# Transformer layer: two gated FFNs around attention and a gated recurrence

A Trainium2 kernel in Tile, and a series of changes to it. Each change is traced through the code, then its result is given.

The kernel runs a whole layer for 512 tokens, multiplying weights and activations as pairs of a float32r high part and a remainder with three matmuls per product. Most FFN and gate products go through `Pairs` and `Halves`, which form seven products per block instead of eight; `Halves` combines them through the PSUM banks `bu`, `bx` and `bc` and the copies in `self.c`. Most large working tiles share the tag `slot` with `NSLOT = 42` buffers, and PSUM tiles share eight banks. `later` and `point` place side work between matmul groups, and the `hooks` lists do the same for the units of `Halves`. Tile derives all waits from the order in which the code writes and reads the tiles.

## The inputs

The reference program's inputs, by name, type and shape:

~~~text
x: float32 [1, 512, 1024]
ffn1_pre_g: float32 [1, 1024]
ffn1_w1: float32 [1, 1024, 2816]
ffn1_w3: float32 [1, 1024, 2816]
ffn1_w2: float32 [1, 2816, 1024]
ffn1_post_g: float32 [1, 1024]
mix_pre_g: float32 [1, 1024]
w_in: float32 [1, 1024, 3584]
conv_w: float32 [1, 4, 1024]
conv_b: float32 [1, 1024]
rg_a_w: float32 [1, 16, 64, 64]
rg_a_b: float32 [1, 1024]
rg_x_w: float32 [1, 16, 64, 64]
rg_x_b: float32 [1, 1024]
lru_lambda: float32 [1, 1024]
w_lru_out: float32 [1, 1024, 1024]
attn_sinks: float32 [1, 16]
rel_bias: float32 [32, 16]
w_attn_out: float32 [1, 1024, 1024]
w_gate: float32 [1, 1024, 2048]
b_gate: float32 [1, 2048]
w_o: float32 [1, 1024, 1024]
mix_post_g: float32 [1, 1024]
ffn2_pre_g: float32 [1, 1024]
ffn2_w1: float32 [1, 1024, 2816]
ffn2_w3: float32 [1, 1024, 2816]
ffn2_w2: float32 [1, 2816, 1024]
ffn2_post_g: float32 [1, 1024]
~~~

## The kernel

This version passes the check below. Parts that the changes do not touch are left out, as marked.

~~~python
from contextlib import ExitStack
import numpy as np
import concourse.bass as bass
import concourse.tile as tile
from concourse import mybir
from concourse._compat import with_exitstack
from concourse.masks import make_identity
F32 = mybir.dt.float32
F32R = mybir.dt.float32r
AF = mybir.ActivationFunctionType
ALU = mybir.AluOpType
P = 128
SEQ = 512
D = 1024
KT = D // P
D_FF = 2816
FT = D_FF // P
NT = SEQ // P
N_HEADS = 16
N_KV = 4
HD = 64
N_BUCKETS = 32
EPS = 1e-6
NEG = -1e30
NREL = 383
# ... lines 26 to 40 left out
def hybrid_layer(ctx: ExitStack, tc: tile.TileContext, a: dict, out: bass.AP):
    nc = tc.nc
    act, dve, pool, pe, sp = nc.scalar, nc.vector, nc.gpsimd, nc.tensor, nc.sync
    cp = ctx.enter_context(tc.tile_pool(name="cp", bufs=1))
    sm = ctx.enter_context(tc.tile_pool(name="sm", bufs=4))
    sb = ctx.enter_context(tc.tile_pool(name="sb", bufs=NSLOT))
    pp = ctx.enter_context(tc.tile_pool(name="pp", bufs=8, space=bass.MemoryType.PSUM))
    uid = [0]
    def slot(shape, dt=F32, name="s"):
        uid[0] += 1
        return sb.tile(shape, dt, tag="slot", name=f"{name}_{uid[0]}")
    def bank(name="ps"):
        uid[0] += 1
        return pp.tile([P, 512], F32, tag="ps", name=f"{name}_{uid[0]}")
    def small(w, name="m", bufs=4):
        uid[0] += 1
        return sm.tile([P, w], F32, tag=f"sm{w}", name=f"{name}_{uid[0]}", bufs={1: 11, 4: 12}.get(w, bufs))
    def f32(ap):
        return ap.bitcast(F32)
    ident = cp.tile([P, P], F32, name="ident")
    vec = cp.tile([P, V_N], F32, name="vec")
    chalf = cp.tile([P, KT], F32, name="chalf")
    cneg = cp.tile([P, KT], F32, name="cneg")
    bhalf = cp.tile([P, 4 * KT + 8], F32, name="bhalf")
    bxh = cp.tile([P, 2, KT], F32, name="bxh")
    veps = cp.tile([P, NT], F32, name="veps")
    cp.tile([P, 168], F32, name="gap")
    sm.tile([P, 240], F32, name="gap2", bufs=1)
    uT = cp.tile([P, 2, KT, SEQ], F32R, name="uT")
# ... lines 70 to 76 left out
    def want(name, tiles):
        order.extend((name, i) for i in tiles)
# ... lines 79 to 106 left out
    def dma_one(k):
        if k not in loaded:
            nm, i = order[k]
            if order[k] in BY_CAST:
                raws[k] = slot([P, D], F32R, name="whi")
                pool.dma_start(out=raws[k], in_=a[nm][i * P : (i + 1) * P, :])
            else:
                raws[k] = slot([P, D], name=f"raw_{nm}{i}")
                sp.dma_start(out=raws[k], in_=a[nm][i * P : (i + 1) * P, :])
            loaded.add(k)
    def dma_to(n):
        while st["dma"] < min(n, len(order)):
            dma_one(st["dma"])
            st["dma"] += 1
# ... lines 121 to 136 left out
    def split_to(n):
        while st["split"] < min(n, len(order)) and st["split"] not in paired:
# ... lines 139 to 153 left out
            st["split"] += 1
    def get(nm, i, ahead=2, rawahead=3):
        k = st["get"]
        assert order[k] == (nm, i), (order[k], nm, i)
        dma_to(k + 1 + ahead)
        split_to(k + 1 + ahead)
        dma_to(st["split"] + rawahead)
        st["get"] += 1
        return pairs.pop(k)
    due = []
    now = [0]
    def later(n, fn, rank=1):
        uid[0] += 1
        due.append((now[0] + n, rank, uid[0], fn))
    def point(flush=False):
        now[0] += 1
        while True:
            first = min((d[0] for d in due), default=None)
            if first is None or (first > now[0] and not flush):
                return
            item = min(d for d in due if d[0] == first) if flush else min((d for d in due if d[0] <= now[0]), key=lambda d: d[1:])
            due.remove(item)
            item[3]()
    def split2(hi, lo, src):
        act.activation(hi, src, AF.Copy)
        dve.tensor_tensor(out=lo, in0=src, in1=f32(hi), op=ALU.subtract)
    def mm_feat(ps, w, c0=0, c1=SEQ, xh=None, xl=None, ks=range(KT)):
        wh, wl = w
        for k in ks:
            s = slice(k * P, (k + 1) * P)
            h_ = uT[:, 0, k, c0:c1] if xh is None else xh[k][:, c0:c1]
            l_ = uT[:, 1, k, c0:c1] if xl is None else xl[k][:, c0:c1]
            pe.matmul(ps[:, c0:c1], wh[:, s], h_, start=k == 0 and c0 == 0, stop=False, skip_group_check=True)
            pe.matmul(ps[:, c0:c1], wl[:, s], h_, start=False, stop=False, skip_group_check=True)
            pe.matmul(ps[:, c0:c1], wh[:, s], l_, start=False, stop=k == KT - 1, skip_group_check=True)
            if c1 - c0 == SEQ and k % 4 == 3:
                point()
    def unit(nm, i, **kw):
        w = get(nm, i)
        ps = bank("f")
        mm_feat(ps, w, **kw)
        return ps
# ... lines 196 to 203 left out
    NEWT = -0.5 * D**0.5
    class Rstd2:
        def first(self, ss, eps=D * EPS):
            self.b, self.v, self.r, self.e, self.r2 = (small(1, x) for x in ("b", "v", "r", "e", "r2"))
            dve.tensor_scalar(out=self.b, in0=ss[:, 0:1], scalar1=eps, scalar2=None, op0=ALU.add)
        def root(self, ss):
            act.activation(self.r, ss[:, 1:2], AF.Abs_reciprocal_sqrt, bias=self.b)
            dve.tensor_scalar(out=self.v, in0=ss[:, 1:2], scalar1=self.b, scalar2=None, op0=ALU.add)
# ... lines 212 to 230 left out
    def waste():
        return rubbish[0] if rubbish else slot([P, D], name="junk")
    def post_norm(acc, t, gpost, scale, dst, after=None, last=False, eps=D * EPS, mid=None, part=None, ns=(0, 1)):
# ... lines 234 to 238 left out
        for j, n in enumerate(ns):
            c, x, o = cs[n], acc[n], part and part[n]
            if o is not None:
                if x is not None:
                    dve.tensor_tensor(out=o, in0=x, in1=o, op=ALU.add)
                x = o
# ... lines 245 to 278 left out
    def transpose_mm(hg):
        banks = []
        for half in range(2):
            ps = bank("tr")
            for k in range(4):
                kk = half * 4 + k
                pe.transpose(ps[:, k * P : (k + 1) * P], hg[:, kk * P : (kk + 1) * P], ident)
            banks.append(ps)
        return banks
    def transpose_out(banks, t, xf=None, parts=(0, 1)):
# ... lines 289 to 303 left out
    def tok_gemm(nm, xs, n, R, gpost_name, scale, gpre_name, first, x_to=None, xf=None, spill=False, then=None, eps=D * EPS, pre=None, at_=None):
        F = n - R
        acc = {}
        w = {}
        def accs(t):
            if t not in acc:
                acc[t] = [bank("acc"), bank("acc")]
            return acc[t]
        x_to = x_to or (lambda k: None)
        if not pre:
            both = min(2, F)
            for k in range(both):
                x_to(k + 1)
                w[k] = get(nm, k, ahead=both - k + 1)
            for tt in ((0, 1), (2, 3)):
                for k in range(both):
# ... lines 320 to 323 left out
            for k in range(both, F):
                x_to(k + 2)
                w[k] = get(nm, k, ahead=2 + (R - 2) * (k + 1) // F)
                for t in range(NT):
                    mm_tok(accs(t), xs[k], t, w[k], k == 0, False)
# ... lines 329 to 334 left out
        def vectors():
            g.extend((bcast(gpost_name), bcast(gpre_name)))
            if not pre:
                pool.tensor_scalar(out=g[1], in0=g[1], scalar1=NEWT, scalar2=None, op0=ALU.mult)
        def tails():
            for i, k in enumerate(tail):
                x_to(F + i + 1)
                w[k] = get(nm, k, ahead=max(0, len(tail) - 1 - i), rawahead=0 if pre else 2)
        def classical(t, n_):
            for k in tail:
                new = k == tail[0] and (t > 1 and n_ == 1 if pre else k == 0)
                mm_tok(accs(t), xs[k], t, w[k], new, k == tail[-1], (n_,), bool(pre))
        def norm(t, mid=None):
            us[t] = norms(acc[t], t, g[0], scale, g[1], spill, ep(t), mid, pre and pre.part(t), (1, 0) if pre and t > 1 else (0, 1))
        if pre:
            G = pre.G
            v_at, root_at, g_at, x_at = at_
            pre.hooks[v_at].append(vectors)
            pre.hooks[root_at].append(lambda: act.activation(small(1, "tiny"), vec[:, 0:1], AF.Abs_reciprocal_sqrt))
            pre.hooks[g_at].append(lambda: act.activation(g[1], g[1], AF.Copy, scale=NEWT))
            x0 = st["get"] + len(tail)
            for i, u in enumerate(x_at):
                pre.hooks[u].append(lambda i=i: dma_to(x0 + i + 1))
            def x_split(i):
                cast_split(x0 + i)
# ... lines 360 to 362 left out
            for t in range(2):
                acc[t] = [pre.bank["bc"][t], pre.bank["bx"][t]]
                for n_ in range(2):
                    classical(t, n_)
            pre.prep(5 * G + LEAD + 2)
            x_split(0)
            norm(0, lambda: x_split(1))
# ... lines 370 to 396 left out
        else:
            tails()
            vectors()
            split_to(st["get"] + len(first))
            dma_to(st["split"] + 2)
            for t in range(NT):
                for n_ in range(2):
# ... lines 404 to 415 left out
        def start(ks=range(KT)):
            i = len(bs)
            ws.append(get(*first[i], ahead=len(first) - 1 - i, rawahead=2))
            bs.append(bank("f"))
            if pre or i < len(first) - 1:
                mm_feat(bs[i], ws[i], 0, 256, ks=ks)
        def between():
            transpose_out(trs[t - 1], t - 1, parts=(0,))
            if not pre:
                transpose_xf(trs[t - 2], t - 2, xf, (0,))
        k0, k1 = range(KT // 2), range(KT // 2, KT)
# ... lines 427 to 448 left out
        if then:
            then()
        if not pre:
            mm_feat(bs[2], ws[2], 0, 256, ks=k0[1:])
            start()
# ... lines 454 to 469 left out
    def get_ahead():
        split_to(st["get"] + 2)
        dma_to(st["split"] + 3)
    def silu_mul(ps1, ps3, t=None, out=None):
        t = t or slot([P, 2, SEQ], name="sw")
# ... lines 475 to 478 left out
    class Hidden:
# ... lines 480 to 483 left out
        def place(self, f, own=None):
            if f in self.seq:
                return own
            g, odd, j = self.where[f]
            if g not in self.eo:
                if self.single[g]:
                    t = slot([P, 2, SEQ], name="hEO")
# ... lines 491 to 494 left out
        def to(self, n):
            while self.done < min(n, len(self.seq)) and self.seq[self.done] in self.f:
                k = self.seq[self.done]
                hT = slot([P, 2, SEQ], F32R, name="hT")
# ... lines 499 to 501 left out
        def __getitem__(self, k):
            return self.t[k]
    class Halves:
        OPERANDS = {"m1": ("b11", 0, 0), "m2": ("b21", 1, 0), "m5": ("b12", 0, 1), "m6": ("b22", 0, 0), "m7": ("b11", 0, 1),
                    "m3": ("b22", 1, 0), "m4": ("b21", 1, 1)}
        BANK = {"m1": "bu", "m6": "bu", "m7": "bu", "m4": "bu", "m5": "bx", "m3": "bx", "m2": "bc"}
        names = ("m1", "m5", "m2", "m6", "m3", "m7", "m4")
        ROOM = {"b11": (0, 0), "b12": (0, 1), "t4": (0, 1), "b22": (1, 0), "b21": (1, 1)}
        def __init__(self, nm, hid, hooks, gs, in_slots, fold=False, lead=None):
            self.fold, self.lead = fold, LEAD if lead is None else lead
            self.nm, self.hid, self.hooks, self.gs, self.in_slots = nm, hid, hooks, gs, in_slots
            self.G = G = len(gs)
            self.loads = [(b, i) for b in ("b11", "b21") for i in range(G)]
            self.cap = 7 * G
            self.again_at = self.names.index("m3") * G - 5
            self.parts = {}
            self.raw, self.ops, self.loaded, self.ready = {}, {}, 0, 0
# ... lines 519 to 524 left out
        def room(self, b, i):
            if len(self.gs[i]) == 2:
                return slot([P, 2, 512], name=f"raw_{self.nm}")
            key, j = (self.ROOM[b][0], i), self.ROOM[b][1]
            if key not in self.shared:
                self.shared[key] = slot([P, 2, 512], name=f"raw_{self.nm}")
            return self.shared[key][:, j : j + 1, :]
        def load(self, n):
            while self.loaded < min(n, len(self.loads)):
                b, i = self.loads[self.loaded]
                self.raw[b, i] = self.room(b, i)
                sp.dma_start(out=self.raw[b, i], in_=self.src(b, i))
                self.loaded += 1
        def x(self, i, odd, half):
            return self.hid.eo[i][odd][:, :, half * 256 : half * 256 + 256]
        def S(self, o, p, q, i, op=ALU.subtract):
            dve.tensor_tensor(out=self.x(i, *o), in0=self.x(i, *p), in1=self.x(i, *q), op=op)
# ... lines 542 to 545 left out
        def once(self, what, i):
            new = (what, i) not in self.did
            self.did.add((what, i))
            return new
        def t1(self, i):
            if self.once("t1", i):
                self.T("b12", "b11", i)
        def t2(self, i):
            if self.once("t2", i):
                self.T("b22", "b12", i)
        def t4(self, i):
            if self.once("t4", i):
                self.T("b21", "b22", i, "t4")
# ... lines 559 to 579 left out
        def sums(self, m, i):
            if m == "m1":
                self.t1(i)
                self.s1(i)
            elif m == "m5":
                self.t2(i)
                del self.raw["b12", i]
                self.S((0, 0), (0, 1), (0, 0), i)
            elif m == "m2":
                self.w7(i)
                self.S((1, 0), (1, 0), (0, 0), i)
                if ("t4", i) not in self.did:
                    self.raw.pop(("b21", i), None)
            elif m == "m6":
                self.S((0, 1), (1, 1), (0, 0), i)
                self.t4(i)
                del self.raw["b22", i]
                self.shared.pop((1, i), None)
            elif m == "m7":
                del self.raw["b11", i]
            elif m == "m4":
                del self.raw["b21", i]
                self.shared.pop((0, i), None)
        def prep(self, n, load=True):
            G = self.G
            while self.ready < min(n, self.cap):
                u = self.ready
                self.ready += 1
                m, i = self.names[u // G], u % G
                J = len(self.gs[i])
                if load:
                    self.load(max(G, u))
                b, odd, half = self.OPERANDS[m]
                own = u not in self.parts
                if not own:
                    hi, lo = self.parts.pop(u)
                else:
                    hi = slot([P, 2, 512], F32R, name="whi")
                    if J == 2:
                        lo = slot([P, 2, 512], F32R, name="wlo")
                    else:
                        hi, lo = hi[:, 0:1, :], hi[:, 1:2, :]
                if u < U_SLOTS or u >= self.in_slots:
                    xs = slot([P, 2, 2, 256], F32R, name="hx")
                else:
                    xs = uT[:, :, (u + 1) % 8, :].rearrange("p e (j c) -> p e j c", j=2)
                if own:
                    split2(hi, lo, self.again.pop(i) if m == "m3" else self.raw[b, i])
                split2(xs[:, 0, :J, :], xs[:, 1, :J, :], self.x(i, odd, half))
                self.ops[u] = hi, lo, xs
                if self.again_at <= u < self.again_at + G:
                    n = u - self.again_at
                    self.again[n] = slot([P, 2, 512], name=f"raw_{self.nm}")[:, : len(self.gs[n]), :]
                    sp.dma_start(out=self.again[n], in_=self.src("b22", n))
                self.sums(m, i)
        def unit(self, u, ts=(0, 1)):
            m, i = self.names[u // self.G], u % self.G
            key = self.BANK[m]
            start = key not in self.bank
            if start:
                self.bank[key] = [bank("hw") for _ in range(2)]
            hi, lo, xs = self.ops[u]
            if ts[-1] == 1:
                del self.ops[u]
            for j in range(len(self.gs[i])):
                for t in ts:
                    ps, c = self.bank[key][t], slice(t * P, (t + 1) * P)
                    pe.matmul(ps, xs[:, 0, j, c], hi[:, j, :], start=start and j == 0, stop=False, skip_group_check=True)
                    pe.matmul(ps, xs[:, 0, j, c], lo[:, j, :], start=False, stop=False, skip_group_check=True)
                    pe.matmul(ps, xs[:, 1, j, c], hi[:, j, :], start=False, stop=i == self.G - 1, skip_group_check=True)
        def out(self, m, ts):
            k, b = {"m1": ("q1", "bu"), "m5": ("q5", "bx"), "m6": ("u", "bu"), "m7": ("q5", "bu"), "m2": ("q1", "bc"), "m3": ("u", "bx")}[m]
            if m in ("m1", "m5", "m6"):
                self.c[k] = slot([P, 2, 512], name="hc")
            for t in ts:
                o, ps = self.c[k][:, t, :], self.bank[b][t]
                if m not in ("m1", "m5", "m6"):
                    dve.tensor_tensor(out=o if m == "m7" else ps, in0=ps, in1=o, op=ALU.add)
                else:
                    act.activation(o, ps, AF.Copy)
        def part(self, t):
            if t < 2 and self.fold:
                return None
            if t < 2:
                return [self.c["q1"][:, t, :], self.c["u"][:, t, :]]
            return [None, self.c["q5"][:, t - 2, :]]
        def step(self, u, ts=(0, 1)):
            self.prep(u + self.lead)
            for fn in self.hooks.get(u, ()):
                fn()
            self.unit(u, ts)
            m = self.names[u // self.G]
            if u % self.G == self.G - 1 and m in ("m1", "m5", "m6", "m7") + (("m2", "m3") if self.fold else ()):
                later(0, lambda: self.out(m, ts), 0)
            point()
    def blocks(nm, hid, pairs, late, h_src, gs, marks, in_slots, loads):
        hooks = {u: [] for u in range(7 * len(gs))}
        def tail_tile(n):
            hid.to(n + 1)
            split_to(st["get"] + n + 1)
        def h_back(t):
            h[t] = slot([P, D], name="h")
            sp.dma_start(out=h[t], in_=h_src(t))
        for at_, fn in zip(marks, (lambda n: dma_to(st["get"] + n + 1), tail_tile, h_back)):
            for n, u in enumerate(at_):
                hooks[u].append(lambda n=n, fn=fn: fn(n))
        half = Halves(nm, hid, hooks, gs, in_slots)
        pairs.more = lambda n: half.load(loads[n])
        ahead = lambda: half.prep(min(half.ready + 1, U_SLOTS))
        end = len(pairs.jobs) - 1
        late[end, 1], late[end, 2 if pairs.R is None else 3] = [ahead], [ahead]
        if pairs.R is None:
            late[end - 4, 1] = [lambda i=i: half.s1(i) for i in range(4)]
            late[end - 3, 1] = [lambda: half.load(3)]
            late[end - 2, 1] = [lambda i=i: half.t1(i) for i in range(2)]
            late[end - 1, 2] = [lambda: half.prep(1, False)]
            late[end, 1] = [lambda: half.t1(2)]
        else:
            late[5, 1].append(lambda: half.s1(0))
            late[9, 1].append(lambda: half.s1(1))
            late[13, 1] = [lambda: half.s1(2)]
            for i in (1, 2, 3):
                late.setdefault((end, i), []).insert(0, lambda i=i: half.t1(i - 1))
            late[end, 1].append(lambda: half.s1(3))
            for i in (3, 4):
                hooks[i - 3].append(lambda i=i: half.t1(i))
        pairs.run(ahead, late)
        return half
    def last_gemm(nm, hid, half, gpost_name, scale):
        G, gpost = half.G, []
        half.hooks[GPOST_AT].append(lambda: gpost.append(bcast(gpost_name)))
        half.hooks[3 * G].append(lambda: act.activation(small(1, "tiny"), veps[:, 0:1], AF.Abs_reciprocal_sqrt))
        for u in range(5 * G):
            half.step(u)
        acc = {t: [half.bank["bc"][t], half.bank["bx"][t]] for t in range(2)}
        def norm(t, ns, last=False):
            o = slot([P, D], name="o")
            def store(nn, c):
                sp.dma_start(out=out[t * P : (t + 1) * P, c], in_=o[:, c])
            post_norm(acc[t], t, gpost[0], scale * NEWT, o, store, last, part=half.part(t), ns=ns)
        half.prep(5 * G + LEAD + 4)
        norm(0, (0, 1))
        half.prep(7 * G)
# ... lines 723 to 733 left out
    QH = 4 * P
    def mm_s(wa, x, ps, more=False, mark=True):
        wh, wl = wa
        for k in range(4):
            s = slice(k * P, (k + 1) * P)
            xh, xl = x(0, k), x(1, k)
            first = k == 0 and not more
            pe.matmul(ps, wh[:, s], xh, start=first, stop=False, skip_group_check=True)
            pe.matmul(ps, wl[:, s], xh, start=False, stop=False, skip_group_check=True)
# ... lines 743 to 745 left out
    class Pairs:
# ... lines 747 to 752 left out
        def raws(self, m):
            k, more = self.k0 + 2 * len(self.jobs), max(0, m + 1 - len(self.jobs))
            dma_to(min(self.k0 + 2 * m + 2, k) + (0 if self.more else more))
            if self.more and more:
                self.more(more)
        def prep(self, m, i, eng=None):
            if m >= len(self.jobs) or (m, i) in self.ready:
                return
            self.ready.add((m, i))
            k = self.k0 + 2 * m
            if i == 0:
                if k not in loaded or k + 1 not in loaded:
                    self.raws(m)
                s12, s34 = slot([P, 2 * QH], name="S12"), slot([P, 2 * QH], name="S34")
                self.w[m] = {"r": (raws.pop(k), raws.pop(k + 1)), "s": (s12, s34)}
            W = self.w[m]
            (ra, rb), (s12, s34) = W["r"], W["s"]
            a11, a12, a21, a22 = ra[:, :QH], ra[:, QH:], rb[:, :QH], rb[:, QH:]
            def both(src, w=2 * QH):
                hi = slot([P, w], F32R, name="whi")
                lo = slot([P, w], F32R, name="wlo")
                split2(hi, lo, src)
                return hi, lo
            def halves(p, a, b):
                W[a] = p[0][:, :QH], p[1][:, :QH]
                W[b] = p[0][:, QH:], p[1][:, QH:]
            def sums34(e):
                e.tensor_tensor(out=s34[:, QH:], in0=a12, in1=s12[:, QH:], op=ALU.subtract)
                e.tensor_tensor(out=s34[:, :QH], in0=a11, in1=a21, op=ALU.subtract)
            if i == 0:
                e = eng or pool
                e.tensor_tensor(out=s12[:, :QH], in0=a21, in1=a22, op=ALU.add)
                e.tensor_tensor(out=s12[:, QH:], in0=s12[:, :QH], in1=a11, op=ALU.subtract)
                if self.R is None:
                    sums34(e)
            elif i == 1:
                halves(both(ra), "a11", "a12")
            elif i == 2:
                if self.R is not None:
                    sums34(dve)
                halves(both(s12), "s1", "s2")
            elif i == 3:
                halves(both(s34), "s3", "s4")
            elif i == 4:
                t = slot([P, 2, QH], F32R, name="w22")
                split2(t[:, 0, :], t[:, 1, :], a22)
                W["a22"] = t[:, 0, :], t[:, 1, :]
            if all((m, x) in self.ready for x in range(5)):
                del W["r"], W["s"]
        def run(self, tail, hooks={}):
            X = self.X
            assert st["get"] == st["split"] == self.k0, (st, self.k0)
            st["get"] = st["split"] = self.k0 + 2 * len(self.jobs)
            last = silu = lambda: None
            for n, (nm, f) in enumerate(self.jobs):
                W = self.w.pop(n)
# ... lines 809 to 821 left out
                at(2)
                if self.R is not None:
                    self.prep(n + 1, 1)
                silu = last() or silu
# ... lines 826 to 851 left out
                if n == len(self.jobs) - 1:
                    tail()
                    if self.R is not None:
                        tail()
                    c11()
                if not first:
                    c1 = self.c1[f]
                    to = self.hid.f
# ... lines 860 to 865 left out
                def last(W=W, bu=bu, c=c, f=f, first=first):
                    mm_s(W.pop("a22"), X["t4"], bu, True)
                    if first and self.R is not None:
                        act.activation(c[:, 1, :256], bu, AF.Copy)
                        dve.tensor_tensor(out=c, in0=c, in1=self.R, op=ALU.mult)
# ... lines 871 to 879 left out
    class GeluPairs(Pairs):
        def run(self, scans, yh, yl, tail, between):
            X, end = self.X, len(self.jobs) - 1
            assert st["get"] == st["split"] == self.k0, (st, self.k0)
            st["get"] = st["split"] = self.k0 + 2 * len(self.jobs)
            self.raws(2)
            last = mult = parts = lambda: None
            gelu = lambda v: act.activation(v, v, AF.Gelu_apprx_tanh)
            for n, (nm, f) in enumerate(self.jobs):
                W = self.w.pop(n)
# ... lines 890 to 929 left out
                def mult(c=c, f=f):
                    dve.tensor_tensor(out=c, in0=c, in1=scans[f // 2], op=ALU.mult)
                def parts(c=c):
                    yh.append(slot([P, 2, SEQ], F32R, name="yh"))
                    yl.append(slot([P, 2, SEQ], F32R, name="yl"))
                    split2(yh[-1], yl[-1], c)
            tail()
# ... lines 937 to 939 left out
    class GatePairs(Pairs):
        def run(self, gz, bias, tail):
            X, end = self.X, len(self.jobs) - 1
            assert st["get"] == st["split"] == self.k0, (st, self.k0)
            st["get"] = st["split"] = self.k0 + 2 * len(self.jobs)
            last = lambda: None
            for n, (nm, f) in enumerate(self.jobs):
                W = self.w[n]
# ... lines 948 to 951 left out
                def gate(ps, i, c0, c1, c=c, f=f):
                    act.activation(c[:, i, c0:c1], ps, AF.Tanh, scale=0.5, bias=bias(f + i))
# ... lines 954 to 991 left out
    NS = 3
    raw3 = [slot([P, D], name="raw_first") for _ in range(NS)]
    pair3 = [(slot([P, D], F32R, name="whi"), slot([P, D], F32R, name="wlo")) for _ in range(NS)]
    st["dma"] = st["split"] = st["get"] = NS
    xts = [slot([P, 2, SEQ], name="xt") for _ in range(KT // 2)]
    def load_x(k, q=sp):
        q.dma_start(out=xts[k // 2][:, k % 2, :], in_=a["xT"][k * P : (k + 1) * P, :])
# ... lines 999 to 1065 left out
    def t_split(n):
        X1[f"t{n + 1}"] = to_slots(tg[n])
    dgs = [slot([P, NT, P], F32R, name="dgs") for _ in range(2)]
    s4 = small(NT, "s4")
    tiny_r = [sm.tile([P, NT], F32R, tag="smr", name=f"rn{n}", bufs=2) for n in range(2)]
# ... lines 1071 to 1111 left out
    def bias_spread(i):
        ev, rows = erow[0][:, :NREL], slice(16 * i, 16 * i + 16)
        pool.dma_start(out=scr[:, rows, :], in_=bass.AP(tensor=ev.tensor, offset=ev.offset, ap=[ev.ap[0], [0, 16], ev.ap[1]]))
# ... lines 1115 to 1145 left out
    def uview(hh, th):
        return lambda e, k: uT[:, e, 4 * hh + k, th * 256 : th * 256 + 256]
    def pair_view(p):
        return lambda e, k: p[e][:, k, :]
# ... lines 1150 to 1153 left out
    def to_uT(src, hh, th):
        v = [uT[:, e, 4 * hh : 4 * hh + 4, th * 256 : th * 256 + 256] for e in range(2)]
        split2(v[0], v[1], src)
        return uview(hh, th)
    def single(nm, i, ahead):
        w = get(nm, i, ahead=ahead)
        ps.append(bank("f"))
        mm_feat(ps[-1], w)
    gates = {}
    def gate(f):
        gates[f] = slot([P, 2, SEQ], name="sw")
        dve.tensor_tensor(out=gates[f][:, 0, :], in0=ps[2 * f], in1=Rb[:, 0, :], op=ALU.mult)
    def swiglu(f):
        t = gates.pop(f)
        hid.f[f] = silu_mul(t[:, 0, :], ps[2 * f + 1], t, hid.place(f, t[:, 1, :]))
    kept = {}
    def keep(u):
        f, i = u // 2, u % 2
        if f not in kept:
            kept[f] = slot([P, 2, SEQ], name="kept")
        act.activation(kept[f][:, i, :], ps[u], AF.Copy)
    def gate_kept(f):
        dve.tensor_tensor(out=kept[f][:, 0, :], in0=kept[f][:, 0, :], in1=Rb[:, 0, :], op=ALU.mult)
    def silu_kept(f):
        act.activation(kept[f][:, 0, :], kept[f][:, 0, :], AF.Silu)
# ... lines 1179 to 1183 left out
    P_ = pairs_a.prep
# ... lines 1185 to 1198 left out
    xts.clear()
    for u, ahead in zip(order[NS : 2 * NC1], [1] * (2 * NC1 - NS - 1) + [0]):
        single(*u, ahead)
    point(True)
    xg.clear()
# ... lines 1204 to 1212 left out
    X1 = pairs_a = late = None
    for fn, at_ in zip((gate_kept, silu_kept, swiglu_kept), KEPT_AT):
        for f, u in zip(range(NG, NC1), at_):
            half.hooks[u].insert(0, lambda f=f, fn=fn: fn(f))
    xf = {(hh, th): slot([P, 4, 256], name="xf") for hh in range(2) for th in range(2)}
    bs = tok_gemm(
        "w2a", hid, FT, len(TAIL_A), "ffn1_post_g", 0.5, "mix_pre_g", [("xr", i) for i in range(4)], xf=xf, spill=True, eps=veps, pre=half,
        at_=(15, 22, 20, X_AT))
    half = None
    hid = None
# ... lines 1223 to 1234 left out
    def vcol(base, i):
        return vec[:, base + i : base + i + 1]
    def hcol(base, i):
        return bhalf[:, base - V_BA + i : base - V_BA + i + 1]
# ... lines 1239 to 1247 left out
    def rg_gates(i):
        s0 = lru[i]
        if i % 2 == 0:
            scans.append(slot([P, 2, SEQ], name="ig"))
        xs = slot([P, 2, SEQ], F32R, name="xcs")
        xc, t, ig = s0[:, 0, :], s0[:, 1, :], scans[i // 2][:, i % 2, :]
# ... lines 1254 to 1296 left out
    def t_hi(key, src):
        X3[key] = slot([P, 4, 256], F32R, name="Xh")
        act.activation(X3[key], src, AF.Copy)
    t_scr = tc.dram_tile([8, P, 4, 256], F32, name="t_scr")
    t_parts = {}
    def t_lo(key, src):
        t_parts[key] = split_dma(src, src, (P, 4, 256), X3[key])
        X3[key] = pair_view(t_parts[key])
    def t_spill(key):
        for e, x in enumerate(t_parts.pop(key)):
            sp.dma_start(out=t_scr[2 * (int(key[1]) - 1) + e], in_=f32(x))
# ... lines 1308 to 1319 left out
    later(PREP_1, lambda: pairs_g.prep(1, 0), 3)
    for n, p in enumerate(RAW_AT):
        later(p, lambda n=n: [dma_one(pairs_g.k0 + 2 * n + j) for j in range(2)], 3)
    lru, scans = {}, []
# ... lines 1324 to 1327 left out
    for i in range(8):
        later(DECAY_AT[i], lambda i=i: rg_decay(i), 3)
        later(SCAN_AT[i], lambda i=i: rg_scan(i), 4)
    xr_ps = dict(enumerate(bs))
    for i in range(4, 8):
        xr_ps[i] = unit("xr", i)
# ... lines 1334 to 1341 left out
    KS = {}
# ... lines 1343 to 1358 left out
    def v_out(t, o):
        v = o.rearrange("p (g d) -> p g d", g=N_KV)
        split2(V2[t // 2][:, t % 2, :, 0, :], V2[t // 2][:, t % 2, :, 1, :], v)
# ... lines 1362 to 1373 left out
    QS = {}
# ... lines 1375 to 1387 left out
    spills = {1: ("t1", "t2"), 2: ("t3", "t4")}
    pairs_g.run(scans, yh, yl, lambda: split_to(st["split"] + 1), lambda n: [t_spill(key) for key in spills.get(n, ())])
    X3 = pairs_g = None
    def ya_out(i, ps):
        m = gz[i // 2][:, i % 2, :]
        dve.scalar_tensor_tensor(out=m, in0=m, scalar=1.0, in1=ps, op0=ALU.add, op1=ALU.mult)
# ... lines 1394 to 1401 left out
    def att_s(g, j):
# ... lines 1403 to 1409 left out
        for hp in range(2):
            ps = bank("s")
            for hh in range(2):
# ... lines 1413 to 1416 left out
                pe.matmul(o, lq, KS[g][:, 1, k0 : k0 + n], start=False, stop=True)
            pss.append(ps)
        def scores():
            for x in range(4):
# ... lines 1421 to 1439 left out
    def att_t(g, j):
        pt = at.pop((g, j))
        kts = (0, 1) if j else (1,)
        PH = slot([P, 2, 512], F32R, name="PH")
        PL = slot([P, 2, 512], F32R, name="PL")
# ... lines 1445 to 1448 left out
        def out():
            for ps, kt in zip(pss, kts):
                split2(PH[:, kt, :], PL[:, kt, :], ps)
# ... lines 1452 to 1464 left out
        def out():
            both = slot([P, 768], name="o")
            lo = both[0:64, :512]
            if j % 2:
                dve.tensor_copy(lo, ps[64:128, :])
            else:
                act.activation(lo, ps[64:128, :], AF.Copy)
            o = both[:, 512:].rearrange("p (a q) -> p a q", a=2)
            hi_, lo_ = (x.rearrange("p (pr par q) -> p pr par q", pr=2, par=2) for x in (ps[0:64, :], lo))
            for par, r0 in ((0, 0), (1, 64)):
                dve.tensor_tensor(out=o[r0 : r0 + 64, :, :], in0=hi_[:, :, par, :], in1=lo_[:, :, par, :], op=ALU.add)
            later(1, lambda: split(o))
# ... lines 1477 to 1481 left out
    def emit_step(n):
        g, j = steps[n]
        if j == 0 and g + 1 < N_KV:
            bias_load(g + 1)
        att_s(g, j)
# ... lines 1487 to 1499 left out
    for nm, i in att_units:
# ... lines 1501 to 1503 left out
        if nm == "lru":
            mm_feat(ps, w, xh=[yh[k // 2][:, k % 2, :] for k in range(KT)], xl=[yl[k // 2][:, k % 2, :] for k in range(KT)])
            later(1, lambda i=i, ps=ps: ya_out(i, ps))
            continue
        mm_feat(ps, w)
        if nm == "wq":
            later(1, lambda i=i, ps=ps: q_out(i, ps))
        else:
            later(1, lambda i=i, ps=ps: gate_out(i, ps))
    pairs_m.run(gz, lambda i: hcol(V_BG, i), lambda: split_to(st["split"] + 1))
    X4 = pairs_m = None
    w = get("wao", 0)
    point(True)
    xh = [OH[k // 2][:, k % 2, :] for k in range(KT)]
    xl = [OL[k // 2][:, k % 2, :] for k in range(KT)]
    mixed = Hidden(TAIL_W, GS_W)
    hooks_w = {u: [] for u in range(7)}
    half_w = Halves("wo", mixed, hooks_w, GS_W, 0, True, 4)
    def mg_out(i, ps):
        t = gz[4 + i // 2][:, i % 2, :]
        dve.scalar_tensor_tensor(out=t, in0=t, scalar=1.0, in1=ps, op0=ALU.add, op1=ALU.mult)
        dve.tensor_tensor(out=mixed.place(i, t), in0=t, in1=gz[i // 2][:, i % 2, :], op=ALU.add)
        if i in TAIL_W:
            m = mixed.t[i] = slot([P, 2, SEQ], F32R, name="mg")
            act.activation(m[:, 0, :], t, AF.Copy)
            later(1, lambda: dve.tensor_tensor(out=m[:, 1, :], in0=t, in1=f32(m[:, 0, :]), op=ALU.subtract), 0)
    hid, tn = Hidden(TAIL_B, GS_B), []
    X2 = {"b11": uview(0, 0), "b21": uview(1, 0), "b22": uview(1, 1)}
    pairs_b = Pairs(("w1b", "w3b"), NC2, FT, X2, hid)
    dma_one(pairs_b.k0)
    dma_one(pairs_b.k0 + 1)
    for i, at_ in enumerate(PB_AT):
        later(at_, lambda i=i: pairs_b.prep(0, i))
    hooks_w[0].append(lambda: dma_to(st["get"] + len(TAIL_W)))
    for i, u in PBW_AT:
        hooks_w[u].append(lambda i=i: pairs_b.prep(0, i))
    half_w.load(1)
    half_w.loads.pop()
    half_w.fetch(0)
    for n, fn in zip(W_AT, (
        lambda: half_w.t1(0), lambda: half_w.rest(0), lambda: half_w.fetch(2), lambda: half_w.t2(0), lambda: half_w.rest(2),
        lambda: half_w.weight(1), lambda: half_w.w7(0), lambda: half_w.t4(0), lambda: half_w.prep(1, False), lambda: half_w.prep(2, False),
        lambda: half_w.weight(3), lambda: half_w.prep(3, False), lambda: half_w.fetch(4), lambda: half_w.prep(4, False), lambda: half_w.rest(4),
    )):
        later(n, fn, 2)
    for i in range(8):
        if i:
            w = get("wao", i, **({4: dict(rawahead=1), 5: dict(rawahead=0), 6: dict(ahead=1, rawahead=0), 7: dict(ahead=0, rawahead=0)}.get(i, {})))
        ps = bank("f")
        mm_feat(ps, w, xh=xh, xl=xl)
        later(1, lambda i=i, ps=ps: mg_out(i, ps))
    del xh, xl, OH, OL, KS, QS, BT
    def h_back(t):
        h[t] = slot([P, D], name="h")
        sp.dma_start(out=h[t], in_=h_scr[t])
    for at_, fn in zip(MARKS_W, (lambda n: split_to(st["get"] + n + 1), h_back)):
        for n, u in enumerate(at_):
            hooks_w[u].append(lambda n=n, fn=fn: fn(n))
    xf = {(hh, th): slot([P, 4, 256], name="xf") for hh in range(2) for th in range(2)}
    def operands():
        act.activation(small(4, "tiny")[:, 0:1], vec[:, 0:1], AF.Silu)
        t = [slot([P, 4, 256], name="T") for _ in range(4)]
        tn.extend(t)
        dve.tensor_tensor(out=t[0], in0=xf[0, 1], in1=xf[0, 0], op=ALU.subtract)
        X2["t1"] = to_slots(t[0])
        dve.tensor_tensor(out=t[1], in0=xf[1, 1], in1=t[0], op=ALU.subtract)
        X2["t2"] = to_slots(t[1])
        pool.tensor_tensor(out=t[2], in0=xf[1, 1], in1=xf[0, 1], op=ALU.subtract)
        pairs_b.prep(1, 0)
    rubbish.append(slot([P, D], name="junk"))
    bs = tok_gemm(
        "wo", mixed, KT, len(TAIL_W), "mix_post_g", 1.0, "ffn2_pre_g",
        [("w1b", 0), ("w3b", 0), ("w1b", 1), ("w3b", 1)], xf=xf, spill=True, then=operands, eps=4.0 * D * EPS, pre=half_w,
        at_=(1, 2, 4, XW_AT))
    half_w = mixed = hooks_w = None
    rubbish.clear()
    dve.tensor_tensor(out=tn[3], in0=xf[1, 0], in1=tn[1], op=ALU.subtract)
    xf.clear()
    hid.f[0] = silu_mul(bs[0], bs[1], out=hid.place(0))
    X2["t3"] = to_slots(tn[2])
    hid.f[1] = silu_mul(bs[2], bs[3], out=hid.place(1))
    del bs
    late = {(0, 1): [lambda: X2.update(t4=to_uT(tn[3], 0, 1)), tn.clear]}
    pairs_b.prep(1, 1)
    half = blocks("w2b", hid, pairs_b, late, lambda t: h_scr[t], GS_B, MARKS_B, 7 * len(GS_B) - 4, LOAD_B)
    X2 = pairs_b = None
    last_gemm("w2b", hid, half, "ffn2_post_g", 0.5)
CONV_AT = (0, 1, 2, 4, 5, 6, 8, 10)
RG_AT = (3, 5, 7, 9, 11, 13, 15, 17)
WARM = 18
ATT_STEP = 2.2
ATT_LAG = (1, 1, 4, 1, 3, 1)
RG_LAG = 2
DECAY_AT = (9, 10, 13, 14, 17, 18, 21, 22)
SCAN_AT = (23,) * 8
SCAN_LAG = (1, 2, 3, 4, 5, 6, 7, 8)
T_AT = (3, 4, 5, 6), (4, 5, 6, 7)
RAW_AT = (18, 27)
PREP_AT = (22, 27, 29, 31, 33)
PREP_1 = 30
NSLOT = 42
WGP = 14
GP_AT = ((0, 36), (1, 38), (2, 39), (3, 40), (4, 42))
GRAW_AT = (29, 30)
TB_AT = (34, 35, 36, 37)
BY_DMA = {("wg", i) for i in range(2)} | {("wao", 5), ("wao", 6), ("wo", 6), ("wo", 7)}
BY_CAST = {("xr", i) for i in range(4)} | {(nm, i) for nm in ("w1b", "w3b") for i in range(2)}
BY_POOL = {("wg", i) for i in range(2, 8)} | {("wk", 0), ("wk", 1)}
TAIL_A = (2, 3)
KEPT_AT = (15, 16), (18, 19), (19, 20)
LEAD = 5
U_SLOTS = 4
LOAD_A, LOAD_B = (0, 3, 5, 5), (0, 4, 5, 6)
GS_A = (4, 6), (8, 10), (12, 14), (16, 18), (0, 20)
MARKS_A = (17, 18), (21, 22), (23, 26, 28, 29)
X_AT = (21, 22, 23, 24)
TAIL_B = ()
GS_B = (0, 2), (4, 6), (8, 10), (12, 14), (16, 18), (20,)
MARKS_B = (), (), (24, 26, 32, 34)
GPOST_AT = 26
TAIL_W = (4, 5, 6, 7)
GS_W = ((0, 2),)
PB_AT = (1, 3, 5)
PBW_AT = ((3, 2), (4, 3))
W_AT = (2, 2, 4, 5, 6, 7, 8, 9, 9, 10, 11, 11, 12, 13, 14)
MARKS_W = (1, 2, 3, 3), (3, 4, 5, 5)
XW_AT = (1, 2, 3, 4)
NC1 = 4
NG = 2
NC2 = 2
def _cols(w):
    k, f = w.shape
    return np.ascontiguousarray(w.reshape(k // P, P, f // P, P).transpose(2, 1, 0, 3)).reshape(-1, k)
def _chan(v):
    return v.reshape(-1, P).T
def kernel(**inputs):
    import concourse.bacc as _bacc
    from concourse.bass_utils import run_bass_kernel_spmd as _run
    i = {k: np.asarray(v) for k, v in inputs.items()}
    x = i["x"].reshape(SEQ, D)
    w_in = i["w_in"][0]
    wv = w_in[:, 1280:1536].reshape(2, 4, P, 256).transpose(0, 2, 1, 3).reshape(2 * P, D)
    vec = np.concatenate(
        [
            _chan(i["conv_w"][0]), _chan(i["conv_b"][0]), _chan(i["rg_a_b"][0]), _chan(i["rg_x_b"][0]),
            _chan(i["lru_lambda"][0]), _chan(i["b_gate"][0]), _chan(i["ffn1_pre_g"][0]),
            np.broadcast_to(i["attn_sinks"][0], (P, N_HEADS)),
        ],
        axis=1,
    )
    host = {
        "x": x, "xT": x.T, "vec": vec, "onehot": _onehot(), "rel_bias": i["rel_bias"],
        "w1a": _cols(i["ffn1_w1"][0]), "w3a": _cols(i["ffn1_w3"][0]), "w2a": i["ffn1_w2"][0],
        "wq": _cols(w_in[:, :1024]), "wk": _cols(w_in[:, 1024:1280]), "wv": wv,
        "xr": _cols(w_in[:, 1536:2560]), "xg": _cols(w_in[:, 2560:]),
        "rg_a_w": i["rg_a_w"][0], "rg_x_w": i["rg_x_w"][0],
        "lru": _cols(i["w_lru_out"][0]), "wao": _cols(i["w_attn_out"][0]), "wg": _cols(i["w_gate"][0]),
        "wo": i["w_o"][0],
        "w1b": _cols(i["ffn2_w1"][0]), "w3b": _cols(i["ffn2_w3"][0]), "w2b": i["ffn2_w2"][0],
# ... lines 1663 to 1667 left out
    for name, v in host.items():
        v = np.ascontiguousarray(v)
        arrays[f"in_{name}_dram"] = v
        aps[name] = nc.dram_tensor(f"in_{name}_dram", v.shape, mybir.dt.from_np(v.dtype), kind="ExternalInput").ap()
    out = nc.dram_tensor("out_0_dram", (SEQ, D), F32, kind="ExternalOutput").ap()
# ... lines 1673 to 1678 left out
~~~

## The check

Each version is built for the chip and then run in the instruction-level simulator with its race detector on. The run must end, and the outputs must be finite and agree with the reference within bounds. A version can fail by a data race (a PSUM bank conflict among them), a semaphore race, a deadlock, NaN or inf, wrong values, a read of memory that it has not written, or a refusal by the build. The simulator fills memory that was never written with NaN and refuses most reads of bytes that still belong to an earlier tile. Tile gives a tile its slot at its first write; tiles of one tag take their slots in the order in which the code first writes them, while other ready work may be reordered; a deadlock over slots is found when the kernel is built.

## Change 1, to the kernel above

~~~diff
--- before.py
+++ after.py
@@ -653,18 +653,16 @@
                 self.c[k] = slot([P, 2, 512], name="hc")
             for t in ts:
                 o, ps = self.c[k][:, t, :], self.bank[b][t]
-                if m not in ("m1", "m5", "m6"):
-                    dve.tensor_tensor(out=o if m == "m7" else ps, in0=ps, in1=o, op=ALU.add)
+                if m == "m7":
+                    dve.tensor_tensor(out=o, in0=ps, in1=o, op=ALU.add)
                 else:
                     act.activation(o, ps, AF.Copy)
         def part(self, t):
-            if t < 2 and self.fold:
-                return None
             if t < 2:
                 return [self.c["q1"][:, t, :], self.c["u"][:, t, :]]
             return [None, self.c["q5"][:, t - 2, :]]
         def step(self, u, ts=(0, 1)):
-            self.prep(u + self.lead)
+            self.prep(u + LEAD)
             for fn in self.hooks.get(u, ()):
                 fn()
             self.unit(u, ts)
~~~

The change makes `Halves.out` add only for `m7` and copy for all other products, drops the `fold` return from `part`, and has `step` prepare `LEAD` rather than `self.lead` units ahead. Two things are to be checked: whether `self.c["q1"]` and `self.c["u"]` still hold `m1` and `m1` plus `m6` when `part` returns them for `half_w`, and whether the earlier `prep` finds `slot` tiles without a wait cycle.

For `half_w`, `fold` is true and G is 1, and the line of `step` with `(("m2", "m3") if self.fold else ())` stands unchanged, so `out` still runs after units 2 and 4. Its table maps "m2" to ("q1", "bc") and "m3" to ("u", "bx"). Both now take `act.activation(o, ps, AF.Copy)`. The first writes `bc`, which holds m2, over `self.c["q1"]`, where m1 was. The second writes `bx`, m5 plus m3, over `self.c["u"]`, where m1 plus m6 was.

`step(0)` now calls `prep(5)`, and `half_w.prep(4, False)` has already made units 0 to 3 ready. Unit u + 4 takes at most `hi`, `lo` and `hx`. `unit(u)` reads operands written earlier and gives three tiles back, so a wait there ends. The order of the preparations, and so every operand, stays.

`norm` receives `bc` and `bx` as `acc[t]` and these overwritten tiles from `part`. For tokens 0 to 255, m1 is gone from the first 512 columns and m1 plus m6 from the rest, so the values are wrong.

Verdict: it gives wrong values.

Result: the version gave wrong values.

~~~text
output 0 (1, 512, 1024): relative error 6.086e-01 (under 2e-2 is asked for); farthest at (0, 63, 882): -5.585773944854736 for 4.5977864265441895
~~~

## Change 2, to the kernel above

~~~diff
--- before.py
+++ after.py
@@ -1574,7 +1574,7 @@
     bs = tok_gemm(
         "wo", mixed, KT, len(TAIL_W), "mix_post_g", 1.0, "ffn2_pre_g",
         [("w1b", 0), ("w3b", 0), ("w1b", 1), ("w3b", 1)], xf=xf, spill=True, then=operands, eps=4.0 * D * EPS, pre=half_w,
-        at_=(1, 2, 4, XW_AT))
+        at_=(2, 1, 5, XW_AT))
     half_w = mixed = hooks_w = None
     rubbish.clear()
     dve.tensor_tensor(out=tn[3], in0=xf[1, 0], in1=tn[1], op=ALU.subtract)
~~~

The change moves three hooks of the `wo` call: `vectors` from unit 1 to 2, the `Abs_reciprocal_sqrt` warm-up from 2 to 1, and the `NEWT` scaling of `g[1]` from 4 to 5. Two things are to be checked: whether `g[1]` is scaled before `norm(0)` reads it, and whether the `bcast` tiles first written at unit 2 get slots without a wait cycle.

With `pre` set, `vectors` leaves `g[1]` unscaled, and only the hook at `g_at` multiplies it by `NEWT`, which is -0.5 * 32 = -16. That hook now sits in `pre.hooks[5]` and runs inside `step(5)`. `GS_W` has one group, so G is 1 and unit 5 is m7, which goes to `bu`. `norm(0)` takes `bc` and `bx`, whose last `Halves` product is m3, unit 4. A call before it, `pre.prep(5 * G + LEAD + 2)`, counts from 5 * G, and `last_gemm` prints the same sequence: `for u in range(5 * G)`, then `norm(0, (0, 1))`. The call `norms(acc[t], t, g[0], scale, g[1]` for t = 0 therefore precedes the scaling.

The two `bcast` tiles are first written at unit 2 instead of unit 1 and stay in use up to the norms. From unit 2 on the same tiles are live as in the kernel, and during unit 1 two fewer, so no slot wait is added. The moved warm-up writes only a "tiny" tile.

Tile keeps the late write behind the earlier read, so tokens 0 to 127 are normalised with a factor that lacks -16, and the second FFN's input is wrong.

Verdict: it gives wrong values.

Result: the version gave wrong values.

~~~text
output 0 (1, 512, 1024): relative error 2.357e-01 (under 2e-2 is asked for); farthest at (0, 47, 47): -2.726958751678467 for 2.3708529472351074
~~~

## Change 3, to the kernel above

~~~diff
--- before.py
+++ after.py
@@ -664,12 +664,12 @@
                 return [self.c["q1"][:, t, :], self.c["u"][:, t, :]]
             return [None, self.c["q5"][:, t - 2, :]]
         def step(self, u, ts=(0, 1)):
-            self.prep(u + self.lead)
+            self.prep(u + LEAD)
             for fn in self.hooks.get(u, ()):
                 fn()
             self.unit(u, ts)
             m = self.names[u // self.G]
-            if u % self.G == self.G - 1 and m in ("m1", "m5", "m6", "m7") + (("m2", "m3") if self.fold else ()):
+            if u % self.G == self.G - 1 and m in ("m1", "m5", "m6", "m7"):
                 later(0, lambda: self.out(m, ts), 0)
             point()
     def blocks(nm, hid, pairs, late, h_src, gs, marks, in_slots, loads):
~~~

The change makes `step` prepare `LEAD` rather than `self.lead` units ahead and stops it scheduling `out` for `m2` and `m3` under `fold`. Two things are to be checked: whether the operands that `half_w` prepares a unit earlier get `slot` tiles without a wait cycle, and whether banks `bc` and `bx` contain the `q1` and `u` terms when `norm` reads them while `part` returns `None`.

`half_w` is the only `Halves` whose `lead` is 4, so `step(0)` now calls `prep(5)` instead of `prep(4)`. `half_w.prep(4, False)` has already made units 0 to 3 ready. Unit u + 4 takes at most three tiles, `hi`, `lo` and `hx`. The matmuls of `unit(u)` read operands written before these and need no later slot tile, and they give three tiles back. A wait there ends, and the preparations keep their order, so no operand changes.

Under `fold`, `out` for "m2" adds `self.c["q1"]` into `bc`, and `out` for "m3" adds `self.c["u"]` into `bx`, both by `dve.tensor_tensor(out=o if m == "m7" else ps, in0=ps, in1=o, op=ALU.add)`. The condition in `step` now lists only m1, m5, m6 and m7, so neither addition is scheduled. By `BANK`, m1 and m6 accumulate in `bu`, never in `bc` or `bx`.

`part` still returns `None` for t < 2, so `norm` receives `bc` with m2 and `bx` with m5 plus m3, and nothing to add to them. For tokens 0 to 255 the terms m1 and m1 plus m6 are missing.

Verdict: it gives wrong values.

Result: the version gave wrong values.

~~~text
output 0 (1, 512, 1024): relative error 5.349e-01 (under 2e-2 is asked for); farthest at (0, 154, 206): -5.4554643630981445 for 3.7520344257354736
~~~
